# A change to a kernel

A Trainium2 kernel in raw Bass. Each change is traced through the code before it is run; then its result is given, and at the end why.

## The inputs

From the reference program:

~~~python
D_MODEL = 2048
BATCH = 1
SEQ = 256
DEPTH = 1
CTX_LEN = 256
GRID_W = 64
N_DIR = 2
D_MIX = D_MODEL
SSD_WIDTH = D_MIX // 2
GDN_WIDTH = D_MIX - SSD_WIDTH
SSD_HEAD_DIM = 64
SSD_HEADS = SSD_WIDTH // SSD_HEAD_DIM
SSD_GROUPS = 2
SSD_HEADS_PER_GROUP = SSD_HEADS // SSD_GROUPS
SSD_STATE = 128
SSD_CONV_DIM = SSD_WIDTH + 2 * SSD_GROUPS * SSD_STATE
GDN_HEAD_DIM = 128
GDN_HEADS = GDN_WIDTH // GDN_HEAD_DIM
GDN_CONV_DIM = 3 * GDN_WIDTH
CONV_K = 5
CHUNK = 128
EPS = 1e-6
OFF_XBC = D_MIX
OFF_DT = OFF_XBC + SSD_CONV_DIM
OFF_QKV = OFF_DT + N_DIR * SSD_HEADS
OFF_BETA = OFF_QKV + GDN_CONV_DIM
OFF_ALPHA = OFF_BETA + N_DIR * GDN_HEADS
IN_DIM = OFF_ALPHA + N_DIR * GDN_HEADS
DEPTH_2 = 2
ATTN_WIDTH = D_MODEL // 2
CONV_WIDTH = D_MODEL - ATTN_WIDTH
N_HEADS = 8
HEAD_DV = ATTN_WIDTH // N_HEADS
HEAD_DK = HEAD_DV // 2
N_CONV_GROUPS = 8
CONV_K_2 = 3
D_FF = 4 * D_MODEL
NUM_BUCKETS = 32
MAX_DISTANCE = 128
MAX_EXACT = NUM_BUCKETS // 2
Q_BLOCK = 128
NEG = -1e30
def setup_inputs(seed=0):
    out = dict(first_inputs(seed))
    for name, value in second_inputs(seed + 1).items():
        if name != "x":
            out[name + "_2"] = value
    return out
def setup_inputs(seed=0):
    import zlib
    import numpy as np
    out = dict(_drawn_inputs(seed))
    spreads = {}
    factors = {'conv_ssd_b': 4.064,
     'ssd_d': 2.739,
     'gdn_norm_w': 3.864,
     'q_norm_g_2': 7.083,
     'k_norm_g_2': 5.802,
     'lambda_q1_2': 2.673,
     'subln_g_2': 4.763}
    for name, (base, spread) in spreads.items():
        noise = np.random.default_rng([zlib.crc32(name.encode()), seed]).standard_normal(out[name].shape)
        drawn = base * np.exp(spread * noise) if base else spread * noise
        out[name] = jnp.asarray(drawn.astype(out[name].dtype))
    for name, factor in factors.items():
        out[name] = (out[name] * factor).astype(out[name].dtype)
    return out
~~~

## The kernel

This version passes the check below. Parts that the changes do not touch are left out, as marked.

~~~python
import math
import numpy as np
import concourse.bass as bass
from concourse import mybir
from contextlib import ExitStack
F32 = mybir.dt.float32
F32R = mybir.dt.float32r
ACT = mybir.ActivationFunctionType
ALU = mybir.AluOpType
AX = mybir.AxisListType
ds = bass.ds
P = 128
D = 2048
KT = D // P
L = 256
T = 512
C = T // P
ROW = 64
HG = 8
# ... lines 20 to 25 stand in the diff
DK = 64
BUCKETS = 32
# ... lines 28 to 35 stand in the diff
U_WOUT = U_SSD + 2 * TS
# ... lines 37 to 46 stand in the diff
N_CONST = KEEP + (6 + 2 * LEVELS) * P
DIST = 384
# ... lines 49 to 69 left out
    def put(name, k, a):
        at = CONST[name] + k * P
        out[:, at:at + P] = a
# ... lines 73 to 90 left out
def bucket_rows():
# ... lines 92 to 96 left out
    large = exact + (ratio * np.float32(BUCKETS - exact)).astype(np.int32)
# ... lines 98 to 103 stand in the diff
        self.n = c + i * (4 * groups)
        self.raw = c % RAW
        self.turn = c // RAW + i * groups
        self.slot = c % SPL
        self.bank = c % 2
    def ahead(self, k):
        return Unit(self.c + k, self.i, self.groups)
class Chain:
    def __init__(self, eng, sem):
        self.eng, self.sem, self.base, self.n = eng, sem, 0, 0
    def begin(self, i, per, start=0):
        self.before, self.per = self.base + self.n, per
        self.base, self.n = i * per + (self.before - start * per), 0
    def end(self, turns):
        assert self.n == self.per, f"{self.n} counted instructions in a turn, not {self.per}"
        self.base, self.n = self.before + turns * self.per, 0
    def add(self, instruction):
        instruction.then_inc(self.sem, 1)
        self.n += 1
    def wait(self):
        self.eng.wait_ge(self.sem, self.base + self.n)
    def link(self, instruction):
        self.add(instruction)
        self.wait()
def build(nc, stream, x_dram, const_dram, bucket_dram, par_dram, rel_dram, out_dram, scratch):
    ctx = ExitStack()
    with ctx:
        def sem(name):
            return ctx.enter_context(nc.semaphore(name))
        arena = ctx.enter_context(nc.sbuf_tensor("arena", [P, 53200], F32))
        top = {"at": 0}
        def put(name, cols, dt=F32, at=None):
            if at is None:
                at = top["at"]
                top["at"] = at + 4 * cols
            assert at + 4 * cols <= 4 * 53200, (name, at + 4 * cols - 4 * 53200)
            assert at % 32 == 0, (name, at)
            return nc.alloc_sbuf_tensor_at(name, [P, cols], dt, offset=ARENA0 + at)
        ARENA0 = nc.sbuf_base - 4 * 53200
        raw = [put(f"raw{r}", D) for r in range(RAW)]
        w_hi = [put(f"w_hi{s}", D, F32R) for s in range(SPL)]
        w_lo = [put(f"w_lo{s}", D, F32R) for s in range(SPL)]
        a_hi = put("a_hi", KT * T, F32R)
        a_lo = put("a_lo", KT * T, F32R)
        X_RES = top["at"]
# ... lines 149 to 151 left out
        by_dist = put("by_dist", DIST, at=4 * (RAW * D + 2 * SPL * D + 2 * KT * T + 16 + DIST))
        keep = put("keep", KEEP)
# ... lines 154 to 159 stand in the diff
        wk_s = put("wk_s", TS * 80)
        scans = top["at"]
        xr = put("xr", KT * T)
# ... lines 163 to 175 stand in the diff
        top["at"] = scans
        g_pad = [put(f"g_pad{j}", w) for j, w in enumerate((272, 528, 528))]
        g_acc = [put(f"g_acc{j}", w, at=X_RES + 4 * a) for j, (w, a) in enumerate(((264, 0), (520, 264), (520, 784)))]
# ... lines 179 to 204 left out
        s_C = put("s_C", 8 * P)
# ... lines 206 to 211 stand in the diff
        h_lo = put("h_lo", KT * L, F32R)
        mo = put("mo", KT * L, at=shared + 4 * KT * L)
        bias = put("bias", 2 * HEADS * L, at=4 * (RAW * D + 2 * SPL * D + KT * L))
# ... lines 215 to 232 left out
        psum = [ctx.enter_context(nc.psum_tensor(f"bank{k}", [P, 512], F32)) for k in range(8)]
        def K(name, k=0, w=P):
            at = CONST[name] + k * P
            return keep[:, at:at + w] if at < KEEP else masks[:, at - KEEP:at - KEEP + w]
        def par(name, k=0, w=1):
            at = PAR[name][0]
            return pars[:, ds(at + k, w)] if not isinstance(k, int) else pars[:, at + k:at + k + w]
# ... lines 240 to 247 stand in the diff
            vn_mm vn_ready s_mm s_ready o_mm osq_ready oss o_rs head_done bc_pad bc_conv bc_ready b_turned
# ... lines 249 to 254 left out
        S = {n: sem(n) for n in names}
        def split_act(act, u):
            act.wait_ge(raw_ready[u.raw], (u.turn + 1) * 16)
            if u.c >= SPL:
                act.wait_ge(unit_done, u.n - SPL + 1)
            act.copy(w_hi[u.slot][:], raw[u.raw][:]).then_inc(hi_ready, 1)
# ... lines 261 to 277 stand in the diff
            acc = psum[u.bank][:, 0:n]
            first, final = (order[0], order[-1]) if order else (0, KT - 1)
            for k in order or range(*part):
                if comes and k in comes[1]:
                    pe.wait_ge(comes[0], comes[1][k])
                wh, wl = (w[u.slot][:, k * P:(k + 1) * P] for w in (w_hi, w_lo))
                pe.matmul(acc, wh, lo[:, k, 0:n], start=(k == first), stop=False)
                pe.matmul(acc, wl, hi[:, k, 0:n], start=False, stop=False)
                last = pe.matmul(acc, wh, hi[:, k, 0:n], start=False, stop=(k == final))
            if part[1] == KT:
                last.then_inc(unit_done, 1)
        u_hi3, u_lo3 = (a[:].rearrange("p (k t) -> p k t", t=T) for a in (a_hi, a_lo))
        y_hi3, y_lo3 = (a[:, 0:KT * L].rearrange("p (k t) -> p k t", t=L) for a in (a_hi, a_lo))
        h_hi3, h_lo3 = (a[:].rearrange("p (k t) -> p k t", t=L) for a in (h_hi, h_lo))
        def leave(eng, k):
            eng.drain().then_inc(S["left"], 1)
            eng.wait_ge(S["left"], 4 * k)
        def d3(ap, n):
            return ap.rearrange("p (a b) -> p a b", b=n)
# ... lines 297 to 302 left out
        def bc(ap2, n):
            return ap2.unsqueeze(2).broadcast_to([P, ap2.shape[1], n])
# ... lines 305 to 307 left out
        def tiles(eng, g, per, body, own=None):
            if g == 0:
                with eng.Fori(0, 2) as i:
                    if own:
                        own.begin(i, per)
                    for t in range(2):
                        body(i, t, True)
                if own:
                    own.end(2)
            else:
                for t in range(4, TS):
                    body(0, t, t + 1 < TS)
# ... lines 320 to 330 left out
        def _(sp):
# ... lines 332 to 349 stand in the diff
                sp.dma_start(out_dram[q * 512:(q + 1) * 512, :].rearrange("(k p) t -> p k t", p=P),
                             d3(x_res[:, q * 4 * L:(q + 1) * 4 * L], L)).then_inc(S["out_done"], 16)
            sp.wait_ge(S["out_done"], 64)
            sp.wait_ge(S["rel_out"], 32)
        @block.gpsimd
        def _(pool):
            own = Chain(pool, S["pool_own"])
# ... lines 357 to 383 stand in the diff
            with pool.Fori(0, HG) as i:
                pool.wait_ge(S["s_ready"], i * 6 + 1)
                pool.tensor_copy(g_w[:], wk_g[:, ds(i * 48, 48)]).then_inc(S["gw_ready"], 1)
                pool.wait_ge(S["l_ready"], i + 1)
                for level in range(LEVELS):
# ... lines 389 to 392 left out
                    for d in range(2):
                        m = pool.tensor_tensor(d3(g_M[level % 2][:, d * 512:d * 512 + 512], P),
# ... lines 395 to 408 stand in the diff
            for e in range(1 + 2 * LAYERS):
# ... lines 410 to 414 left out
                src, ready, at = (mo, S["mo_ready"], 0) if e == 0 else (x_res, S["sx_upd"], (e - 1) * KT)
# ... lines 416 to 435 left out
        def _(pe):
# ... lines 437 to 447 left out
            pe.wait_ge(S["ld_par"], 32)
# ... lines 449 to 486 stand in the diff
                        unit_mm(pe, Unit(U_GDN + 4 + j, i), u_hi3, u_lo3, T if j in (1, 2) else L, part=(k0, k1))
# ... lines 488 to 531 left out
                for step in range(4):
# ... lines 533 to 549 left out
                    for d in range(2):
# ... lines 551 to 554 left out
                        if step < 3:
                            mm(psum[2 + d][:, 0:P], g_ke[:, b * P:(b + 1) * P], v, start=True, stop=True).then_inc(S["s_mm"], 1)
                        if step >= 2:
                            a = d * 2 + c
                            m = mm(psum[4][:, c * P:(c + 1) * P], v, g_A[:, a * P:(a + 1) * P],
                                   start=False, stop=(step == 3), skip_group_check=True)
                m.then_inc(S["o_mm"], 1)
# ... lines 562 to 573 stand in the diff
            unit_mm(pe, Unit(U_SSD + 1), u_hi3, u_lo3, L)
# ... lines 575 to 581 left out
            for g in range(2):
                def tile(i, t, more):
# ... lines 584 to 598 left out
# ... lines 599 to 604 stand in the diff
                        for c in range(2):
                            o = psum[7][e * 64:e * 64 + 64, c * P:(c + 1) * P]
                            for d in range(2):
# ... lines 608 to 611 left out
                                m = mm(o, s_H[:, s:s + 64], s_C[:, b * P:(b + 1) * P], start=False, stop=(d == 1),
                                       skip_group_check=True)
                    m.then_inc(S["y_mm"], 1)
                tiles(pe, g, 0, tile)
                pe.wait_ge(S["grp_sq"], g + 1)
# ... lines 617 to 623 stand in the diff
            pe.wait_ge(S["turned_ready"], 16)
            for k in range(8):
                if k >= 6:
                    pe.wait_ge(S["flip_read"], k - 5)
                mm(psum[2 + k % 6][:], K("flip"), turned[:, k * 512:(k + 1) * 512], start=True, stop=True).then_inc(S["flip_mm"], 1)
# ... lines 629 to 707 left out
        def _(act):
            own = Chain(act, S["act_own"])
            f = act.activation
            def root(out, in_, tmp, scale, last, bias=None):
                own.link(f(tmp, in_, ACT.Ln, bias=EPS_C, scale=scale))
# ... lines 713 to 761 stand in the diff
                bank = psum[v.bank]
                m = act.copy(rows4(g_pad[j][:, 2:PADW]), d3(bank[:, 0:L], ROW))
                if j:
                    m = act.copy(g_pad[j][:, PADW:PADW + L], bank[:, L:T])
                m.then_inc(S["pad_ready"], 1)
                split_act(act, v.ahead(2))
# ... lines 768 to 774 left out
            def head(i, more):
# ... lines 776 to 819 left out
                f(g_X[:, 0:L], psum[4][:, 0:L], ACT.Square).then_inc(S["osq_ready"], 1)
# ... lines 821 to 828 stand in the diff
            act.preload_act_table_set(LOG_EXP)
            with act.Fori(0, HG - 1) as i:
                own.begin(i, 3)
# ... lines 832 to 838 stand in the diff
                act.wait_ge(unit_done, u.n + 1)
# ... lines 840 to 873 left out
            for g in range(2):
                def tile(i, t, more):
# ... lines 876 to 878 left out
                    f(s_C[:, T:2 * T], psum[4][:], ACT.Exp).then_inc(S["s_exp"], 1)
# ... lines 880 to 883 left out
# ... lines 884 to 890 stand in the diff
            act.dma_start(d3(x_res[:], L), x_dram[:, 0:L].rearrange("(k p) t -> p k t", p=P)).then_inc(S["x_loaded"], 16)
            def projected4(i):
                for j in range(4):
                    u = Unit(U_WOUT + j, i)
                    act.wait_ge(unit_done, u.n + 1)
                    act.copy(mo[:, ds(i * (4 * L) + j * L, L)], psum[u.bank][:, 0:L]).then_inc(S["mo_ready"], 1)
# ... lines 897 to 921 left out
            for l in range(LAYERS):
# ... lines 923 to 987 left out
                for kind, q in MLP_ORDER:
                    def turn_(i, j):
                        u = Unit(c + j, i)
                        if kind == "up":
                            at = (l * FQ + q) * KT + j + 1
                            act.wait_ge(unit_done, u.n + 1)
                            f(hbuf[:, (j % 2) * L:(j % 2) * L + L], psum[u.bank][:, 0:L], ACT.Relu).then_inc(S["relu_ready"], 1)
                            split_act(act, u.ahead(2))
# ... lines 996 to 1004 stand in the diff
            own = Chain(dve, S["dve_own"])
            tt, ts, stt = dve.tensor_tensor, dve.tensor_scalar, dve.scalar_tensor_tensor
            def conv(pad, acc, n, weight):
                own.link(ts(acc[:, 0:n], pad[:, 0:n], weight(0), None, ALU.mult))
                for k in range(1, TAPS):
                    m = stt(acc[:, 0:n], pad[:, k:k + n], weight(k), acc[:, 0:n], ALU.mult, ALU.add)
# ... lines 1011 to 1042 stand in the diff
            dve.wait_ge(S["sm_soft"], 1)
# ... lines 1044 to 1049 stand in the diff
                b = d3(psum[3][:, d * 192:d * 192 + 192], 48)
                dve.tensor_copy(cum3[:, :, d * 16:d * 16 + 16], b[:, :, d * 16:d * 16 + 16])
# ... lines 1052 to 1057 stand in the diff
                return wk_g[:].rearrange("p (h k d c) -> p h k d c", k=6, d=2, c=C)[:, :, kind]
# ... lines 1059 to 1064 left out
            for d in range(2):
# ... lines 1066 to 1068 left out
                tt(head_cols(3)[:, :, d], by_head(tm3[:, :, 64:80])[:, :, d], by_head(exp3[:, :, 32:48])[:, :, d], ALU.mult)
# ... lines 1070 to 1090 stand in the diff
                for d in range(2):
# ... lines 1092 to 1150 left out
                dve.wait_ge(S["o_rs"], i + 1)
# ... lines 1152 to 1166 stand in the diff
                dve.wait_ge(S["bc_pad"], j + 1)
                if j:
                    dve.wait_ge(S["bc_ready"], j)
                conv(s_pad, s_acc, 520 if j < 2 else 262,
                     lambda k: par("conv_ssd", (8 + j) * TAPS + k)).then_inc(S["bc_conv"], 1)
            def conv_tile(i, t):
# ... lines 1173 to 1178 stand in the diff
            for g in range(2):
                def tile(i, t, more):
# ... lines 1181 to 1191 left out
# ... lines 1192 to 1197 stand in the diff
                    for d in range(2):
# ... lines 1199 to 1221 left out
                    dve.wait_ge(S["y_mm"], i * 2 + (t + 1))
# ... lines 1223 to 1234 stand in the diff
                tt(a_lo[:, x], x_res[:, x], a_hi[:, x], ALU.subtract).then_inc(S["y_ready"], 1)
            lam = d3(par("lam", 0, LAYERS * 4 * DK), DK)
            own.link(tt(d3(b_s[:, 0:4 * DK], DK), lam[:, 0:8:2], lam[:, 1:8:2], ALU.mult))
            dve.tensor_reduce(small[:, 16:20], d3(b_s[:, 0:4 * DK], DK), AX.X, ALU.add).then_inc(S["lam_d"], 1)
# ... lines 1239 to 1265 left out
                def low(g):
                    dve.wait_ge(S["h_hi_ready"], e * 8 + g + 1)
                    tt(h_lo[:, g * T:(g + 1) * T], hbuf[:, (g % 2) * T:(g % 2) * T + T], h_hi[:, g * T:(g + 1) * T],
                       ALU.subtract).then_inc(S["h_ready2"], 1)
# ... lines 1270 to 1279 left out
            for l in range(LAYERS):
# ... lines 1281 to 1345 left out
                def add_to_x(i, c, j, signal):
                    u = Unit(c + j, i)
                    dve.wait_ge(unit_done, u.n + 1)
                    x = x_res[:, ds(i * (4 * L) + j * L, L)]
# ... lines 1350 to 1356 stand in the diff
# ... lines 1357 to 1360 left out
                for kind, q in MLP_ORDER:
                    def turn_(i, j):
                        if kind == "up":
# ... lines 1364 to 1367 left out
                            tt(a_lo[:, tile], hbuf[:, (2 + j % 2) * L:(3 + j % 2) * L], a_hi[:, tile], ALU.subtract
# ... lines 1369 to 1375 stand in the diff
def run(eng, turn, last):
    with eng.Fori(0, 3 if last else 4) as i:
        for j in range(4):
            turn(i, j)
    if last:
        for j in range(4):
            turn(3, j)
# ... lines 1383 to 1385 left out
def kernel(**inputs):
# ... lines 1387 to 1397 left out
    z, x, bc = columns(w_in[:, 0:2048]), columns(w_in[:, xbc:xbc + 1024]), columns(w_in[:, xbc + 1024:dt])
# ... lines 1399 to 1413 left out
    stream = np.concatenate(parts)
# ... lines 1415 to 1418 left out
    def par(name, v):
        at, w = PAR[name]
        assert v.shape == (P, w), (name, v.shape)
        pars[:, at:at + w] = v
# ... lines 1423 to 1456 left out
    scratch = [nc.dram_tensor("by_distance", (2 * HEADS, DIST), F32, kind="Internal").ap(),
               nc.dram_tensor("bias_table", (P, 2 * HEADS * L), F32, kind="Internal").ap()]
# ... lines 1459 to 1461 left out
~~~

## The check

Each version is built for the chip and then run in the instruction-level simulator with its race detector on. The run must end, and the outputs must be finite and agree with the reference within bounds. A version can fail by a data race, a semaphore race, a deadlock, NaN or inf, wrong values, a read of memory that it has not written, or a refusal by the build. The simulator fills memory that was never written with NaN and refuses most reads of bytes that still belong to an earlier tile.

## Change 1, to the kernel above

~~~diff
--- before.py
+++ after.py
@@ -20,6 +20,7 @@
 TS = 8
 TAPS = 5
 EPS = 1e-6
+SMALL_AT = 7776
 BIG = 1e30
 LEVELS = 7
 HEADS = 8
@@ -28,8 +29,9 @@
 LAYERS = 2
 LOG_EXP = "natural_log_exp_and_others"
 FQ = 4
+N_GATE = 16
 U_ADA = 0
-U_SMALL = 48
+U_SMALL = 48 - N_GATE
 U_GDN = U_SMALL + 1
 U_BC = U_GDN + 4 * HG
 U_SSD = U_BC + 4
@@ -37,10 +39,12 @@
 U_LAYER = U_WOUT + KT
 N_IN2 = 6 * HEADS
 N_LAYER = N_IN2 + KT + 2 * FQ * KT
-N_UNITS = U_LAYER + LAYERS * N_LAYER
+N_SEQ = U_LAYER + LAYERS * N_LAYER
+N_UNITS = N_SEQ + N_GATE
 RAW = 4
 SPL = 2
-EARLY = 8
+PAIRS = 4
+GATE_ROW = 32
 CONST = {"ident": 0, "ones": P, "flip": 2 * P, "blk": 3 * P, "sel": 4 * P}
 KEEP = 4 * P + 8
 CONST.update({"tri": KEEP, "pos": KEEP + 2 * P, "neg": KEEP + 4 * P, "level": KEEP + 6 * P})
@@ -98,6 +102,12 @@
     bucket = np.where(n < exact, n, np.minimum(large, BUCKETS - 1))
     bucket = np.where(dist < 0, BUCKETS, bucket)
     return (np.arange(BUCKETS + 1)[:, None] == bucket[None, :]).astype(np.float32)
+def ada_group(g):
+    return g // 2 + (4 if g % 2 == 0 else 0)
+def stream_row(n):
+    if not isinstance(n, int):
+        return n + N_GATE
+    return ada_group(n // 4) * 4 + n % 4 if n < U_SMALL else n + N_GATE
 class Unit:
     def __init__(self, c, i=0, groups=1):
         self.c, self.i, self.groups = c, i, groups
@@ -154,6 +164,7 @@
         pars = put("pars", (N_PAR + 7) // 8 * 8)
         mods = put("mods", 96)
         cols = put("cols", 8)
+        cs = put("cs", 2 * KT)
         shared = top["at"]
         masks = put("masks", N_CONST - KEEP)
         wk_g = put("wk_g", HG * 48)
@@ -163,13 +174,12 @@
         xsq = put("xsq", 2 * T)
         rs1 = put("rs1", T)
         ln1 = put("ln1", T)
-        mrow = put("mrow", 512)
-        cs = put("cs", 2 * KT)
+        mrow = [put(f"mrow{k}", 512, at=X_RES + 4 * (1536 + 512 * k)) for k in range(2)]
         c4 = put("c4", 4 * KT, F32R)
         coef = put("coef", 2 * KT)
-        top["at"] = scans
-        sm = put("sm", T)
-        sm_e = put("sm_e", T)
+        sm = put("sm", T, at=X_RES + 4 * 3072)
+        sm_e = put("sm_e", T, at=X_RES + 4 * 3584)
+        top["at"] = scans + 4 * SMALL_AT
         tm = put("tm", C * P)
         gcum, gtot, gend, gexp, gdec = (put(n, C * 48) for n in ("gcum", "gtot", "gend", "gexp", "gdec"))
         gmul = put("gmul", 8)
@@ -206,6 +216,8 @@
         s_H = put("s_H", 6 * P)
         s_y = put("s_y", L)
         s_r = put("s_r", L)
+        gate_raw = [put("gate_raw0", 1024, at=shared + 4 * 6 * P), put("gate_raw1", 1024)]
+        gate_acc = put("gate_acc", 512, at=shared + 4 * (6 * P + 1024))
         top["at"] = shared
         h_hi = put("h_hi", KT * L, F32R)
         turned = put("turned", KT * L, at=shared)
@@ -240,8 +252,11 @@
         IDENT, ONES = K("ident"), K("ones")
         EPS_C, QS_C, ONE_C, ZERO_C = (cols[:, k:k + 1] for k in range(4))
         raw_ready = [sem(f"raw_ready{r}") for r in range(RAW)]
+        ld_x = [sem(f"ld_x{r}") for r in range(4)]
+        gate_in = [sem(f"gate_in{r}") for r in range(2)]
         hi_ready, lo_ready, unit_done = sem("hi_ready"), sem("lo_ready"), sem("unit_done")
-        names = """ld_par ld_x ld_masks ld_rel half_hi cols_set c_silu c_ready sq1 x_sq x_sq_used ss1 rs1_ready xr_ready
+        names = """ld_par ld_masks ld_rel cols_set c_silu c_ready sq0 sq0_used x_sq x_sq_used ss1 rs1_ready coef_set shift_set
+            gate_used gate_mm
             mrow_ready ada_cols u_f32 u_hi u_ready sm_lin sm_soft sm_mul sm_beta sm_turned tm_ready sm_sums
             sm_cum sm_exp left pads_set pad_ready conv_done gw_ready g_rows g_ss sq_ready gr_ready kn_ready gram
             dpre dexp tok_used l_ready aq_ready m_ready x_mm xp_ready first_ut uu_mm ut_ready nw_mm nw_ready
@@ -261,17 +276,6 @@
         def split_dve(dve, u):
             dve.wait_ge(hi_ready, u.n + 1)
             dve.tensor_tensor(w_lo[u.slot][:], raw[u.raw][:], w_hi[u.slot][:], ALU.subtract).then_inc(lo_ready, 1)
-        def split_act_halves(act, u):
-            act.wait_ge(raw_ready[u.raw], (u.turn + 1) * 16)
-            if u.c >= SPL:
-                act.wait_ge(unit_done, u.n - SPL + 1)
-            act.copy(w_hi[u.slot][:, 0:D // 2], raw[u.raw][:, 0:D // 2]).then_inc(S["half_hi"], 1)
-            act.copy(w_hi[u.slot][:, D // 2:D], raw[u.raw][:, D // 2:D]).then_inc(hi_ready, 1)
-        def split_dve_halves(dve, u):
-            for half, ready in ((slice(0, D // 2), S["half_hi"]), (slice(D // 2, D), hi_ready)):
-                dve.wait_ge(ready, u.n + 1)
-                m = dve.tensor_tensor(w_lo[u.slot][:, half], raw[u.raw][:, half], w_hi[u.slot][:, half], ALU.subtract)
-            m.then_inc(lo_ready, 1)
         def unit_mm(pe, u, hi, lo, n, comes=None, order=None, part=(0, KT)):
             if part[0] == 0:
                 pe.wait_ge(lo_ready, u.n + 1)
@@ -332,18 +336,18 @@
             def load(n, r, wait):
                 if wait is not None:
                     sp.wait_ge(lo_ready, wait)
-                sp.dma_start(raw[r][:], stream[ds(n, 1) if not isinstance(n, int) else slice(n, n + 1)]
+                at = stream_row(n)
+                sp.dma_start(raw[r][:], stream[ds(at, 1) if not isinstance(at, int) else slice(at, at + 1)]
                              .rearrange("a p m -> p (a m)")).then_inc(raw_ready[r], 16)
-            for n in range(RAW):
-                load(n, n, None)
-            for r in range(RAW):
-                load(RAW + r, r, r + 1)
+            for r in range(4):
                 sp.dma_start(d3(xr[:, r * 4 * T:(r + 1) * 4 * T], T),
-                             x_dram[r * 512:(r + 1) * 512, :].rearrange("(k p) t -> p k t", p=P)).then_inc(S["ld_x"], 16)
-            with sp.Fori(2, N_UNITS // RAW) as i:
+                             x_dram[r * 512:(r + 1) * 512, :].rearrange("(k p) t -> p k t", p=P)).then_inc(ld_x[r], 16)
+            for n in range(U_SMALL + RAW):
+                load(n, n % RAW, n - RAW + 1 if n >= RAW else None)
+            with sp.Fori(U_SMALL // RAW + 1, N_SEQ // RAW) as i:
                 for r in range(RAW):
                     load(i * RAW + r, r, i * RAW + (r - RAW + 1))
-            for n in range(N_UNITS // RAW * RAW, N_UNITS):
+            for n in range(N_SEQ // RAW * RAW, N_SEQ):
                 load(n, n % RAW, n - RAW + 1)
             for q in range(4):
                 sp.wait_ge(S["x_final"], 4 * (q + 1))
@@ -357,27 +361,14 @@
             pool.dma_start(relb[0:BUCKETS, :], rel_dram).then_inc(S["ld_rel"], 16)
             pool.dma_start(onehot[0:BUCKETS + 1, :], bucket_dram).then_inc(S["ld_rel"], 16)
             pool.memset(relb[BUCKETS:BUCKETS + 1, :], -BIG).then_inc(S["rel_set"], 1)
-            pool.dma_start(masks[:], const_dram[:, KEEP:N_CONST]).then_inc(S["ld_masks"], 16)
             pool.wait_ge(S["rel_set"], 1)
             pool.memset(EPS_C, EPS)
             pool.memset(QS_C, -0.5 * math.log(HG * 16))
             pool.memset(ONE_C, 1.0)
             pool.memset(ZERO_C, 0.0).then_inc(S["cols_set"], 1)
-            own.add(pool.memset(xsq[:, T:2 * T], 0.0))
-            pool.wait_ge(S["ld_x"], 64)
-            with pool.Fori(0, KT) as i:
-                own.begin(i, 2)
-                x = xr[:, ds(i * T, T)]
-                own.link(pool.tensor_tensor(xsq[:, 0:T], x, x, ALU.mult))
-                own.link(pool.tensor_tensor(xsq[:, T:2 * T], xsq[:, T:2 * T], xsq[:, 0:T], ALU.add))
-            own.end(KT)
-            pool.tensor_copy(xsq[:, 0:T], xsq[:, T:2 * T]).then_inc(S["sq1"], 1)
-            pool.wait_ge(S["rs1_ready"], 1)
-            with pool.Fori(0, KT) as i:
-                x = xr[:, ds(i * T, T)]
-                pool.tensor_tensor(x, x, rs1[:], ALU.mult).then_inc(S["xr_ready"], 1)
-            leave(pool, 1)
-            leave(pool, 2)
+            pool.wait_ge(S["ss1"], 1)
+            pool.dma_start(masks[:], const_dram[:, KEEP:N_CONST]).then_inc(S["ld_masks"], 16)
+            pool.wait_ge(S["u_ready"], KT)
             for j in range(3):
                 last = pool.memset(g_pad[j][:], 0.0)
             last.then_inc(S["pads_set"], 1)
@@ -395,14 +386,23 @@
                                                d3(g_L[:, d * 512:d * 512 + 512], P),
                                                over(K("level", d * LEVELS + level), 4), ALU.mult)
                     m.then_inc(S["m_ready"], 1)
-            leave(pool, 3)
+            leave(pool, 1)
             pool.memset(s_pad[:], 0.0).then_inc(S["pads_set"], 1)
+            def gate_load(i, t, h):
+                row = i * 4 + (GATE_ROW + t * 2 + h // 2)
+                src = stream[ds(row, 1) if not isinstance(row, int) else slice(row, row + 1), :,
+                             (h % 2) * 1024:(h % 2 + 1) * 1024]
+                pool.dma_start(gate_raw[h % 2][:], src.rearrange("a p m -> p (a m)")).then_inc(gate_in[h % 2], 16)
             for g in range(2):
                 def columns_of(i, t, more):
                     pool.wait_ge(S["h_ready"], i * 2 + (t + 1))
                     pool.tensor_copy(s_w[:], wk_s[:, ds(i * 160 + t * 80, 80)]).then_inc(S["sw_ready"], 1)
+                    for h in range(4):
+                        if not (isinstance(i, int) and t < 4) and not (t == 0 and h < 2):
+                            pool.wait_ge(S["gate_used"], i * 8 + (t * 4 + h - 1))
+                        gate_load(i, t, h)
                 tiles(pool, g, 0, columns_of)
-            leave(pool, 4)
+            leave(pool, 2)
             pool.wait_ge(S["rel_out"], 16)
             pool.dma_start(d3(turned[:], L), bass.AP(scratch[0].tensor, 0, [[1, P], [DIST, 2 * HEADS], [1, L]])
                            ).then_inc(S["turned_ready"], 16)
@@ -449,38 +449,48 @@
             pe.wait_ge(S["ld_rel"], 32)
             pe.wait_ge(S["rel_set"], 1)
             mm(psum[5][0:16, 0:DIST], relb[0:BUCKETS + 1, :], onehot[0:BUCKETS + 1, :], start=True, stop=True).then_inc(S["rel_mm"], 1)
+            for k in range(KT):
+                pe.wait_ge(S["sq0"], k + 1)
+                m = mm(psum[4][:], ONES, xsq[:, (k % 2) * T:(k % 2 + 1) * T], start=(k == 0), stop=(k == KT - 1))
+                m.then_inc(S["sq0_used" if k < KT - 1 else "ss1"], 1)
             pe.wait_ge(S["c_ready"], 1)
-            def modulation(i):
+            def to_columns(g):
+                pe.wait_ge(S["mrow_ready"], g + 1)
+                if g >= 2:
+                    pe.wait_ge(S["shift_set" if g % 2 else "coef_set"], g // 2)
+                for j in range(4):
+                    at = ada_group(g) * 8 + j * 2
+                    m = mm(psum[3 + 2 * (g % 2)][:, at:at + 2], mrow[g % 2][0:4, j * P:(j + 1) * P], K("sel", 0, 2)[0:4, :],
+                           start=True, stop=True)
+                m.then_inc(S["ada_cols"], 1)
+            for g in range(2 * PAIRS):
                 for q in range(4):
-                    u = Unit(q, i)
+                    u = Unit(4 * g + q)
                     for w, ready in ((w_hi, hi_ready), (w_lo, lo_ready)):
                         pe.wait_ge(ready, u.n + 1)
                         for k in range(4):
-                            m = mm(psum[2][0:4, :], c4[:, (q * 4 + k) * 4:(q * 4 + k) * 4 + 4], w[u.slot][:, k * 512:(k + 1) * 512],
+                            m = mm(psum[6 + g % 2][0:4, :], c4[:, (q * 4 + k) * 4:(q * 4 + k) * 4 + 4],
+                                   w[u.slot][:, k * 512:(k + 1) * 512],
                                    start=(q + k == 0 and w is w_hi), stop=(q * 4 + k == 15 and w is w_lo))
                     m.then_inc(unit_done, 1)
-                pe.wait_ge(S["mrow_ready"], i + 1)
-                for j in range(4):
-                    m = mm(psum[3][:, ds(i * 8 + j * 2, 2)], mrow[0:4, j * P:(j + 1) * P], K("sel", 0, 2)[0:4, :],
-                           start=True, stop=True)
-                m.then_inc(S["ada_cols"], 1)
-            with pe.Fori(0, EARLY) as i:
-                modulation(i)
-            pe.wait_ge(S["sq1"], 1)
-            mm(psum[4][:], ONES, xsq[:, 0:T], start=True, stop=True).then_inc(S["ss1"], 1)
-            with pe.Fori(EARLY, 12) as i:
-                modulation(i)
+                    if q == 2 and g:
+                        to_columns(g - 1)
+            to_columns(2 * PAIRS - 1)
+            def first_unit(j):
+                unit_mm(pe, Unit(U_GDN + j), u_hi3, u_lo3, T if j in (1, 2) else L)
             unit_mm(pe, Unit(U_SMALL), u_hi3, u_lo3, T, comes=(S["u_ready"], {k: k + 1 for k in range(KT)}))
-            leave(pe, 1)
+            first_unit(0)
             pe.wait_ge(S["sm_beta"], 1)
             turn(2, [sm_e[:, c * P:(c + 1) * P] for c in range(C)]).then_inc(S["sm_turned"], 1)
+            first_unit(1)
             pe.wait_ge(S["tm_ready"], 1)
             pe.wait_ge(S["ld_masks"], 16)
             log = d3(tm[:], P)[:, :, 0:48]
             for d in range(2):
                 mm(d3(psum[3][:, d * 192:d * 192 + 192], 48), K("tri", d), log, start=True, stop=True)
             mm(d3(psum[4][:, 0:192], 48), ONES, log, start=True, stop=True).then_inc(S["sm_sums"], 1)
-            leave(pe, 2)
+            first_unit(2)
+            first_unit(3)
             def head(i, more):
                 def ahead(j, k0, k1):
                     if more:
@@ -562,12 +572,10 @@
                 pe.wait_ge(S["osq_ready"], i + 1)
                 mm(psum[5][:, 0:L], ONES, g_X[:, 0:L], start=True, stop=True).then_inc(S["oss"], 1)
                 ahead(3, 14, KT)
-            for j in range(4):
-                unit_mm(pe, Unit(U_GDN + j), u_hi3, u_lo3, T if j in (1, 2) else L)
             with pe.Fori(0, HG - 1) as i:
                 head(i, True)
             head(HG - 1, False)
-            leave(pe, 3)
+            leave(pe, 1)
             for j in range(4):
                 unit_mm(pe, Unit(U_BC + j), u_hi3, u_lo3, T if j < 2 else L)
             unit_mm(pe, Unit(U_SSD), u_hi3, u_lo3, T)
@@ -599,6 +607,13 @@
                     m.then_inc(S["st_mm"], 1)
                     if more:
                         unit_mm(pe, nxt.ahead(1), u_hi3, u_lo3, L)
+                    if t % 2:
+                        pe.wait_ge(S["gate_used"], i * 8 + (t * 4 + 4))
+                        for j in range(4):
+                            at = L + 4 * (t // 2) + j
+                            m = mm(psum[7][:, ds(i * 4 + at, 1)] if not isinstance(i, int) else psum[7][:, at:at + 1],
+                                   gate_acc[:, j * P:(j + 1) * P], ONES[:, 0:1], start=True, stop=True, skip_group_check=True)
+                        m.then_inc(S["gate_mm"], 1)
                     pe.wait_ge(S["s_mc_ready"], i * 2 + (t + 1))
                     pe.wait_ge(S["h_ready"], i * 2 + (t + 2))
                     for e in range(2):
@@ -617,7 +632,7 @@
                 for k in range(4):
                     m = mm(psum[7][:, 0:L], ONES, s_M[:, k * L:(k + 1) * L], start=(k == 0), stop=(k == 3))
                 m.then_inc(S["grp_ss"], 1)
-            leave(pe, 4)
+            leave(pe, 2)
             quarters = (S["y_ready"], {4 * q: q + 1 for q in range(4)})
             for j in range(4):
                 unit_mm(pe, Unit(U_WOUT + j), y_hi3, y_lo3, L, None if j else quarters)
@@ -713,49 +728,6 @@
                 f(out, tmp, ACT.Exp, bias=ZERO_C if bias is None else bias, scale=-0.5).then_inc(S[last], 1)
             act.dma_start(keep[:], const_dram[:, 0:KEEP]).then_inc(S["ld_par"], 16)
             act.dma_start(pars[:, 0:N_PAR], par_dram).then_inc(S["ld_par"], 16)
-            act.wait_ge(S["ld_par"], 32)
-            act.wait_ge(S["cols_set"], 1)
-            own.link(f(cs[:], par("c", 0, 2 * KT), ACT.Silu))
-            act.copy(d3(c4[:], 4)[:, :, 0:2], d3(cs[:], 2)).then_inc(S["c_silu"], 1)
-            split_act_halves(act, Unit(0))
-            split_act_halves(act, Unit(1))
-            act.preload_act_table_set(LOG_EXP)
-            act.wait_ge(S["rel_copy"], 1)
-            act.dma_start(scratch[0], by_dist[0:16, :]).then_inc(S["rel_out"], 16)
-            def modulation(i):
-                for q in range(4):
-                    u = Unit(q, i)
-                    act.wait_ge(unit_done, u.n + 1)
-                    if q == 3:
-                        act.copy(mrow[0:4, :], psum[2][0:4, :]).then_inc(S["mrow_ready"], 1)
-                    split_act_halves(act, u.ahead(2))
-            with act.Fori(0, EARLY) as i:
-                modulation(i)
-            act.wait_ge(S["ss1"], 1)
-            root(rs1[:], psum[4][:], ln1[:], 1.0 / D, "rs1_ready")
-            with act.Fori(EARLY, 12) as i:
-                modulation(i)
-            for k in range(KT):
-                act.wait_ge(S["u_f32"], k + 1)
-                act.copy(a_hi[:, k * T:(k + 1) * T], xr[:, k * T:(k + 1) * T]).then_inc(S["u_hi"], 1)
-            leave(act, 1)
-            act.wait_ge(S["sm_lin"], 1)
-            own.link(f(sm_e[:], sm[:], ACT.Abs))
-            own.link(f(sm_e[:], sm_e[:], ACT.Exp, scale=-1.0))
-            f(gmul[:, 0:1], par("a_log"), ACT.Exp)
-            f(sm_e[:], sm_e[:], ACT.Ln, bias=ONE_C).then_inc(S["sm_soft"], 1)
-            split_act(act, Unit(U_SMALL + 2))
-            act.wait_ge(S["sm_mul"], 1)
-            f(sm_e[64:96, :], sm[64:96, :], ACT.Exp, scale=-1.0).then_inc(S["sm_beta"], 1)
-            act.wait_ge(S["sm_turned"], 1)
-            act.copy(tm[:], psum[2][:]).then_inc(S["tm_ready"], 1)
-            act.wait_ge(S["sm_cum"], 1)
-            f(gexp[:], gcum[:], ACT.Exp)
-            f(gdec[:], gtot[:], ACT.Exp)
-            f(gend[:], gend[:], ACT.Exp).then_inc(S["sm_exp"], 1)
-            leave(act, 2)
-            act.wait_ge(S["pads_set"], 1)
-            act.wait_ge(S["rel_out"], 16)
             def padded(u, j):
                 v = u.ahead(j)
                 act.wait_ge(unit_done, v.n + 1)
@@ -821,8 +793,61 @@
                 act.preload_act_table_set(LOG_EXP)
                 act.wait_ge(S["oss"], i + 1)
                 root(g_M[0][:, L:2 * L], psum[5][:, 0:L], g_M[0][:, 0:L], 1.0 / P, "o_rs")
-            for j in range(3):
-                padded(Unit(U_GDN), j)
+            act.wait_ge(S["cols_set"], 1)
+            for k in range(KT):
+                if k % 4 == 0:
+                    act.wait_ge(ld_x[k // 4], 16)
+                if k >= 2:
+                    act.wait_ge(S["sq0_used"], k - 1)
+                f(xsq[:, (k % 2) * T:(k % 2 + 1) * T], xr[:, k * T:(k + 1) * T], ACT.Square).then_inc(S["sq0"], 1)
+            act.wait_ge(S["ld_par"], 32)
+            own.link(f(cs[:], par("c", 0, 2 * KT), ACT.Silu))
+            act.copy(d3(c4[:], 4)[:, :, 0:2], d3(cs[:], 2)).then_inc(S["c_silu"], 1)
+            split_act(act, Unit(0))
+            split_act(act, Unit(1))
+            act.preload_act_table_set(LOG_EXP)
+            act.wait_ge(S["ss1"], 1)
+            root(rs1[:], psum[4][:], ln1[:], 1.0 / D, "rs1_ready")
+            act.wait_ge(S["rel_copy"], 1)
+            act.dma_start(scratch[0], by_dist[0:16, :]).then_inc(S["rel_out"], 16)
+            def modulation_row(g):
+                act.wait_ge(unit_done, 4 * g + 4)
+                act.copy(mrow[g % 2][0:4, :], psum[6 + g % 2][0:4, :]).then_inc(S["mrow_ready"], 1)
+            def high(k):
+                act.wait_ge(S["u_f32"], k + 1)
+                act.wait_ge(S["shift_set"], k // 4 + 1)
+                for v in range(2):
+                    x = slice(k * T + v * L, k * T + (v + 1) * L)
+                    m = f(a_hi[:, x], xr[:, x], ACT.Identity, bias=mods[:, 2 * k + v:2 * k + v + 1])
+                m.then_inc(S["u_hi"], 1)
+            for n in range(2, U_SMALL + 2):
+                split_act(act, Unit(n))
+                if n % 4 == 1 and n > 4:
+                    modulation_row(n // 4 - 1)
+                k = (n - 12) // 8 * 4 + n % 4
+                if n >= 12 and n % 8 >= 4:
+                    high(k)
+            for k in range(KT - 4, KT):
+                high(k)
+            act.wait_ge(S["sm_lin"], 1)
+            split_act(act, Unit(U_SMALL + 2))
+            own.link(f(sm_e[:], sm[:], ACT.Abs))
+            own.link(f(sm_e[:], sm_e[:], ACT.Exp, scale=-1.0))
+            f(gmul[:, 0:1], par("a_log"), ACT.Exp)
+            f(sm_e[:], sm_e[:], ACT.Ln, bias=ONE_C).then_inc(S["sm_soft"], 1)
+            act.wait_ge(S["sm_mul"], 1)
+            f(sm_e[64:96, :], sm[64:96, :], ACT.Exp, scale=-1.0).then_inc(S["sm_beta"], 1)
+            act.wait_ge(S["pads_set"], 1)
+            act.wait_ge(S["rel_out"], 16)
+            padded(Unit(U_GDN), 0)
+            act.wait_ge(S["sm_turned"], 1)
+            act.copy(tm[:], psum[2][:]).then_inc(S["tm_ready"], 1)
+            padded(Unit(U_GDN), 1)
+            act.wait_ge(S["sm_cum"], 1)
+            f(gexp[:], gcum[:], ACT.Exp)
+            f(gdec[:], gtot[:], ACT.Exp)
+            f(gend[:], gend[:], ACT.Exp).then_inc(S["sm_exp"], 1)
+            padded(Unit(U_GDN), 2)
             for j in range(3):
                 m = silu(0, 0, j)
             own.link(m)
@@ -832,7 +857,7 @@
                 head(i, True)
             own.end(HG - 1)
             head(HG - 1, False)
-            leave(act, 3)
+            leave(act, 1)
             act.wait_ge(S["pads_set"], 2)
             for j in range(4):
                 u = Unit(U_BC + j)
@@ -884,7 +909,7 @@
                 f(s_M[:], x_res[:, g * 4 * L:(g + 1) * 4 * L], ACT.Square).then_inc(S["grp_sq"], 1)
                 act.wait_ge(S["grp_ss"], g + 1)
                 root(s_y[:], psum[7][:, 0:L], s_r[:], 1.0 / 512, "grp_rs")
-            leave(act, 4)
+            leave(act, 2)
             for q in range(4):
                 act.copy(a_hi[:, q * 1024:(q + 1) * 1024], x_res[:, q * 1024:(q + 1) * 1024]).then_inc(S["y_hi"], 1)
             act.wait_ge(S["y_ready"], 4)
@@ -996,9 +1021,9 @@
                             act.wait_ge(S["sq_relu"], i * 4 + at)
                             tile = i * (4 * L) + ((q % 2) * KT + j) * L
                             act.copy(a_hi[:, ds(tile, L)], hbuf[:, (2 + j % 2) * L:(3 + j % 2) * L]).then_inc(S["hi_relu"], 1)
-                        elif not isinstance(i, int) or u.c + i * 4 + 2 < N_UNITS:
+                        elif not isinstance(i, int) or u.c + i * 4 + 2 < N_SEQ:
                             split_act(act, u.ahead(2))
-                    run(act, turn_, c + KT == N_UNITS)
+                    run(act, turn_, c + KT == N_SEQ)
                     c += KT
         @block.vector
         def _(dve):
@@ -1011,32 +1036,56 @@
                     if k < TAPS - 1:
                         own.link(m)
                 return m
+            def conv_head(i, h, j):
+                dve.wait_ge(S["pad_ready"], i * 3 + (h * 3 + j + 1))
+                conv(g_pad[j], g_acc[j], 520 if j else 262,
+                     lambda k: par("conv_gdn", i * TAPS + ((j * HG + h) * TAPS + k))).then_inc(S["conv_done"], 1)
             dve.wait_ge(S["c_silu"], 1)
             tt(d3(c4[:], 4)[:, :, 2:4], d3(cs[:], 2), d3(c4[:], 4)[:, :, 0:2], ALU.subtract).then_inc(S["c_ready"], 1)
             dve.wait_ge(S["rel_mm"], 1)
             dve.tensor_copy(by_dist[0:16, :], psum[5][0:16, 0:DIST]).then_inc(S["rel_copy"], 1)
-            split_dve_halves(dve, Unit(0))
-            split_dve_halves(dve, Unit(1))
-            with dve.Fori(0, 12) as i:
-                for q in range(4):
-                    split_dve_halves(dve, Unit(q + 2, i))
-            dve.wait_ge(S["ada_cols"], 12)
-            dve.wait_ge(S["xr_ready"], KT)
-            own.link(tt(d3(mods[:], 2), d3(psum[3][:, 0:96], 2), bc(par("b_ada", 0, 48), 2), ALU.add))
-            own.link(stt(d3(coef[:], 2), d3(mods[:, 32:64], 2), 1.0, bc(par("pre", 0, KT), 2), ALU.add, ALU.mult))
+            split_dve(dve, Unit(0))
+            split_dve(dve, Unit(1))
+            def coefs(p):
+                dve.wait_ge(S["ada_cols"], 2 * p + 1)
+                x = slice(32 + 8 * p, 40 + 8 * p)
+                tt(d3(mods[:, x], 2), d3(psum[3][:, x], 2), bc(par("b_ada", 16 + 4 * p, 4), 2), ALU.add).then_inc(S["coef_set"], 1)
+                dve.wait_ge(S["coef_set"], p + 1)
+                own.link(stt(d3(coef[:, 8 * p:8 * p + 8], 2), d3(mods[:, x], 2), 1.0, bc(par("pre", 4 * p, 4), 2),
+                             ALU.add, ALU.mult))
+            def shifts(p):
+                dve.wait_ge(S["ada_cols"], 2 * p + 2)
+                x = slice(8 * p, 8 * p + 8)
+                tt(d3(mods[:, x], 2), d3(psum[5][:, x], 2), bc(par("b_ada", 4 * p, 4), 2), ALU.add).then_inc(S["shift_set"], 1)
+                dve.wait_ge(S["shift_set"], p + 1)
+            def scaled(k):
+                for v in range(2):
+                    x = xr[:, k * T + v * L:k * T + (v + 1) * L]
+                    m = stt(x, x, coef[:, 2 * k + v:2 * k + v + 1], rs1[:, v * L:(v + 1) * L], ALU.mult, ALU.mult)
+                m.then_inc(S["u_f32"], 1)
             def low(k):
                 dve.wait_ge(S["u_hi"], k + 1)
-                tt(a_lo[:, k * T:(k + 1) * T], xr[:, k * T:(k + 1) * T], a_hi[:, k * T:(k + 1) * T],
-                   ALU.subtract).then_inc(S["u_ready"], 1)
-            for k in range(KT):
                 for v in range(2):
-                    x = xr[:, k * T + v * L:k * T + (v + 1) * L]
-                    m = ts(x, x, coef[:, 2 * k + v:2 * k + v + 1], mods[:, 2 * k + v:2 * k + v + 1], ALU.mult, ALU.add)
-                m.then_inc(S["u_f32"], 1)
-                if k:
-                    low(k - 1)
-            low(KT - 1)
-            leave(dve, 1)
+                    x = slice(k * T + v * L, k * T + (v + 1) * L)
+                    m = stt(a_lo[:, x], xr[:, x], mods[:, 2 * k + v:2 * k + v + 1], a_hi[:, x], ALU.add, ALU.subtract)
+                m.then_inc(S["u_ready"], 1)
+            for n in range(2, U_SMALL + 2):
+                split_dve(dve, Unit(n))
+                if n == 7:
+                    dve.wait_ge(S["rs1_ready"], 1)
+                if n % 8 == 7:
+                    coefs(n // 8)
+                if n % 8 == 3 and n > 8:
+                    shifts(n // 8 - 1)
+                if n >= 8 and n % 8 < 4 and n < U_SMALL:
+                    scaled((n // 8 - 1) * 4 + n % 8)
+                if n >= 13 and (n - 13) % 8 < 4:
+                    low((n - 13) // 8 * 4 + (n - 13) % 8)
+            for k in range(KT - 4, KT):
+                scaled(k)
+            shifts(PAIRS - 1)
+            for k in range(KT - 4, KT):
+                low(k)
             dve.wait_ge(unit_done, U_SMALL + 1)
             ts(sm[:], psum[0][:], par("sign"), par("dt_bias"), ALU.mult, ALU.add).then_inc(S["sm_lin"], 1)
             split_dve(dve, Unit(U_SMALL + 2))
@@ -1044,6 +1093,9 @@
             own.add(stt(sm[:], sm[:], 0.0, sm_e[:], ALU.max, ALU.add))
             own.link(tt(gmul[:, 1:2], gmul[:, 0:1], par("mul"), ALU.mult))
             ts(sm_e[:], sm[:], gmul[:, 1:2], None, ALU.mult).then_inc(S["sm_mul"], 1)
+            dve.wait_ge(S["ld_masks"], 16)
+            split_dve(dve, Unit(U_GDN + 2))
+            conv_head(0, 0, 0)
             dve.wait_ge(S["sm_sums"], 1)
             cum3, tot3, end3, exp3, dec3 = (d3(a[:], 48) for a in (gcum, gtot, gend, gexp, gdec))
             for d in range(2):
@@ -1052,6 +1104,8 @@
                 own.add(dve.tensor_copy(cum3[:, :, 32 + d * 8:40 + d * 8], b[:, :, 32 + d * 8:40 + d * 8]))
             own.link(dve.tensor_copy(gtot[:], psum[4][:, 0:192]))
             tt(gend[:], gtot[:], gcum[:], ALU.subtract).then_inc(S["sm_cum"], 1)
+            split_dve(dve, Unit(U_GDN + 3))
+            conv_head(0, 0, 1)
             dve.wait_ge(S["sm_exp"], 1)
             tm3 = d3(tm[:], P)
             def head_cols(kind, k=0):
@@ -1070,21 +1124,15 @@
                 for kind, a in ((0, tm3[:, :, 0:32]), (1, cum3[:, :, 0:32]), (2, tm3[:, :, 96:128]), (4, dec3[:, :, 0:32])):
                     dve.tensor_copy(tile_cols(kind, d), by_tile(a, d))
                 tt(tile_cols(3, d), by_tile(tm3[:, :, 96:128], d), by_tile(end3[:, :, 0:32], d), ALU.mult)
-            leave(dve, 2)
             dve.memset(g_S[:, 0:P], 0.0).then_inc(S["head_done"], 1)
             dve.memset(g_S[:, P:2 * P], 0.0).then_inc(S["tile_done"], 1)
             dve.memset(g_vn[:, 0:P], 0.0).then_inc(S["s_ready"], 1)
             dve.memset(g_vn[:, P:2 * P], 0.0).then_inc(S["h_ready"], 1)
-            dve.wait_ge(S["ld_masks"], 16)
             def col(kind, d, c):
                 k = kind * 8 + d * 4 + c
                 return g_w[:, k:k + 1]
             def cols4(kind, d):
                 return g_w[:, kind * 8 + d * 4:kind * 8 + d * 4 + 4]
-            def conv_head(i, h, j):
-                dve.wait_ge(S["pad_ready"], i * 3 + (h * 3 + j + 1))
-                conv(g_pad[j], g_acc[j], 520 if j else 262,
-                     lambda k: par("conv_gdn", i * TAPS + ((j * HG + h) * TAPS + k))).then_inc(S["conv_done"], 1)
             def head(i, more):
                 u = Unit(U_GDN, i)
                 dve.wait_ge(S["g_rows"], i + 1)
@@ -1152,15 +1200,14 @@
                 own.link(stt(g_vn[:], psum[4][:, 0:L], par("gdn_norm"), g_M[0][:, L:2 * L], ALU.mult, ALU.mult))
                 z = x_res[:, ds(i * L + HG * L, L)]
                 tt(z, z, g_vn[:], ALU.mult).then_inc(S["head_done"], 1)
-            for j in range(3):
-                split_dve(dve, Unit(U_GDN + j + 2))
-                conv_head(0, 0, j)
+            split_dve(dve, Unit(U_GDN + 4))
+            conv_head(0, 0, 2)
             with dve.Fori(0, HG - 1) as i:
                 own.begin(i, 13)
                 head(i, True)
             own.end(HG - 1)
             head(HG - 1, False)
-            leave(dve, 3)
+            leave(dve, 1)
             dve.wait_ge(S["pads_set"], 2)
             for j in range(4):
                 split_dve(dve, Unit(U_BC + j + 2))
@@ -1173,6 +1220,20 @@
                 dve.wait_ge(S["sx_pad"], i * 2 + (t + 1))
                 conv(s_pad, s_acc, 520, lambda k: par("conv_ssd", i * (2 * TAPS) + (t * TAPS + k))).then_inc(S["sx_conv"], 1)
                 split_dve(dve, Unit(U_SSD + 2 * t + 2, i))
+            def gate_sums(i, t):
+                for h in range(4):
+                    dve.wait_ge(gate_in[h % 2], i * 64 + 16 * (2 * t + h // 2 + 1))
+                    for k in range(2):
+                        kt = (t % 2) * 8 + h * 2 + k
+                        w, c = gate_raw[h % 2][:, k * 512:(k + 1) * 512], cs[:, 2 * kt:2 * kt + 1]
+                        if kt == 0:
+                            m = ts(gate_acc[:], w, c, None, ALU.mult)
+                        else:
+                            m = stt(gate_acc[:], w, c, gate_acc[:], ALU.mult, ALU.add)
+                        if k == 0:
+                            own.link(m)
+                    m.then_inc(S["gate_used"], 1)
+                    dve.wait_ge(S["gate_used"], i * 8 + (4 * t + h + 1))
             dve.wait_ge(S["bc_ready"], 4)
             conv_tile(0, 0)
             dve.wait_ge(S["bc_tok"], 1)
@@ -1192,6 +1253,7 @@
                     for d in range(2):
                         m = tt(d3(s_de[:, d * T:(d + 1) * T], 64), d3(psum[2][:], 64), bc(s_w[:, 48 + d * 8:56 + d * 8], 64), ALU.mult)
                     m.then_inc(S["s_de_ready"], 1)
+                    gate_sums(i, t)
                     for d in range(2):
                         tt(d3(s_dt[:, d * L:(d + 1) * L], 64), d3(psum[2][:, 0:L], 64), bc(s_w[:, 32 + d * 8:36 + d * 8], 64), ALU.mult)
                     dve.wait_ge(S["st_mm"], i * 2 + (t + 1))
@@ -1223,12 +1285,14 @@
                     own.link(stt(s_y[:], s_x[t % 2][:, 0:L], par("skip", i * 2 + t), psum[7][:, 0:L], ALU.mult, ALU.add))
                     z = x_res[:, ds(i * (2 * L) + t * L, L)]
                     tt(z, z, s_y[:], ALU.mult).then_inc(S["tile_done"], 1)
-                tiles(dve, g, 2 * 11, tile, own)
+                tiles(dve, g, 2 * 15, tile, own)
                 dve.wait_ge(S["grp_rs"], g + 1)
                 for k in range(4):
                     x = x_res[:, (g * 4 + k) * L:(g * 4 + k + 1) * L]
                     stt(x, x, par("ssd_norm", g * 4 + k), s_y[:], ALU.mult, ALU.mult)
-            leave(dve, 4)
+            dve.wait_ge(S["gate_mm"], 4)
+            tt(mods[:, 64:96:2], psum[7][:, L:L + KT], par("b_ada", 32, KT), ALU.add)
+            leave(dve, 2)
             for q in range(4):
                 dve.wait_ge(S["y_hi"], q + 1)
                 x = slice(q * 1024, (q + 1) * 1024)
@@ -1350,7 +1414,7 @@
                     m = tt(x, x, psum[u.bank][:, 0:L], ALU.add)
                     if signal:
                         m.then_inc(S[signal], 1)
-                    if not isinstance(i, int) or u.c + i * 4 + 2 < N_UNITS:
+                    if not isinstance(i, int) or u.c + i * 4 + 2 < N_SEQ:
                         split_dve(dve, u.ahead(2))
                 with dve.Fori(0, KT // 4) as i:
                     for j in range(4):
@@ -1369,7 +1433,7 @@
                                ).then_inc(S["mlp_ready"], 1)
                         else:
                             add_to_x(i, c, j, None if q < 3 else "sx_upd" if l + 1 < LAYERS else "x_final")
-                    run(dve, turn_, c + KT == N_UNITS)
+                    run(dve, turn_, c + KT == N_SEQ)
                     c += KT
 def lam_init(l):
     return 0.8 - 0.6 * math.exp(-0.3 * l)
~~~

### Trace

1. Hunks in order.
- Constants: `U_SMALL` 48 to 32, `N_SEQ` split off `N_UNITS`, `PAIRS`, `GATE_ROW`, `SMALL_AT`.
- `ada_group` and `stream_row` map units to stream rows.
- Layout: `cs` before `shared`; `mrow` doubled and `sm`, `sm_e` inside X_RES; `tm` and the `g*` sums at scans+7776; `gate_raw`, `gate_acc`.
- Semaphores: `ld_x[4]`, `gate_in[2]`, `sq0`, `sq0_used`, `coef_set`, `shift_set`, `gate_used`, `gate_mm`; the halves go.
- SP: load order. Pool: squares removed, masks later, gate loads, two `leave` calls instead of four.
- PE: squares in bank 4, modulation in banks 6/7, columns in 3/5, first units early, gate columns in bank 7.
- ACT and DVE: the matching code, `2 * 15` in `tiles`.

2. Constants: U_GDN=33, U_BC=65, U_SSD=69, U_WOUT=85, U_LAYER=101, N_LAYER=48+16+128=192, N_SEQ=485, N_UNITS=501. The old total was 117+384=501, so the stream's length stands. Every later unit moves by 16, so raw, slot and bank parities are kept. Row of unit 32 is 48 and of unit 484 is 500. Units 0..31 read ada groups 4,0,5,1,6,2,7,3; rows 32..47 remain for the gate.

3. SP: static n=0..35, then `Fori(9, 121)` gives 36..483, then 484. The wait `n - RAW + 1` frees the same ring slot. Each `ld_x[r]` carries one DMA and a wait for 16. Closed.

4. Squares: ACT writes half k%2 after `sq0_used` k-1; PE waits `sq0` k+1. For k=2 the wait is 1, for k=15 it is 14, and PE gives `sq0_used` for k=0..14 and `ss1` at 15. Bank 4 is one group with `start=(k == 0)`. ACT's `root` waits `ss1`. DVE waits `rs1_ready` before it rewrites xr, so ACT's reads of xr are behind it.

5. Could the modulation deadlock? First trips: ACT n=5 splits, then row 0 waits `unit_done` 4. PE calls `to_columns(0)` after unit 6. DVE n=7 waits `ada_cols` 1; unit 6 needs only splits of n=6. Then n=11 `shifts(0)` waits 2, given after unit 10. ACT n=12 `high(0)` needs `u_f32` 1 (DVE n=8) and `shift_set` 1 (DVE n=11). DVE n=13 `low(0)` needs `u_hi` 1 (ACT n=12).
Middle: `scaled(4..7)` at 16..19, `shifts(1)` at 19, `high(4..7)` at 20..23, `low(4..7)` at 21..24.
Last: `coefs(3)` at n=31 waits 7, after unit 30; ACT row 7 falls at n=33; `to_columns(7)` gives 8; the trailing loops finish 12..15. No cycle.

6. Reuse of banks and rows: bank 6 is rewritten by group g+2, whose first unit needs a split of unit 4g+8 that ACT issues after row g at n=4g+5. `mrow[g%2]` is rewritten after `unit_done` 4g+12, past `to_columns(g)` on PE. Bank 3 is rewritten at g=2 after `coef_set` 1, bank 5 at g=3 after `shift_set` 1. Bank 5's earlier distance table is copied by DVE before the split of unit 0. The columns agree: g=2p writes 32+8p, g=2p+1 writes 8p, with biases 16+4p and 4p.

7. Values: `high` rounds xr+shift with ACT `Identity` and a per-partition bias; `low` computes (xr+shift)-a_hi. `scaled` multiplies by coef and rs1, with coef linked before it. The ScalarE activations page of the Trainium skill counts the cheap functions, identity's kind, as present in every table set, so the preloaded set serves.

8. Overlays. sm at X_RES+3072 and sm_e at 3584 lie beyond mrow (1536..2560), by_dist (400..784) and g_acc (0..1304). tm spans 7776..8288 of scans, the sums end at 9248, gmul at 9256; these cover the tail of xr, xsq and the start of rs1. ACT writes gmul after `sm_lin`, which DVE gives after its last `scaled`; tm comes later. Pool clears g_pad after `u_ready` 16, behind all reads of xr. g_acc covers by_dist, but `padded` first waits `rel_out` 16. Whether g buffers pass 7776 stands in lines left out.

9. Removed `leave` 1 and 2: what replaces them? Unit 34 writes bank 0, last read by DVE for `sm_lin`; PE has waited `sm_beta`. Unit 35 writes bank 1, read by `padded(0)`; its split follows that copy on ACT and `lo_ready` 36 follows the split. Unit 36 writes bank 0 after `padded(1)` likewise. Banks 3 and 4 are read before `split_dve(U_GDN + 3)`, which unit 36 needs. Bank 2 is covered by `tm_ready`. wk_g reaches Pool through `s_ready`, after the column writes on DVE.
Order of waits: ACT does padded 0, tm, padded 1, `sm_cum`, padded 2; DVE does split 35, conv 0, `sm_sums`, `sm_cum`, split 36, conv 1, `sm_exp`. Each wait is met by something earlier on another engine. The `left` counts are 4 and 8 with four engines.

10. Gate loads. Pool, load N=8i+4t+h, waits `gate_used` N-1, which frees load N-2. At i=1, t=0, h<2 no such wait is made. Does that overwrite live data? Pool first waits `h_ready` 3; PE's wait for `i * 2 + (t + 2)` after `st_mm` points to that increment in DVE's tile after `st_mm`, behind `gate_sums`. The increment itself is left out; the printed order closes it.
`gate_in[h%2]`: two DMAs a tile, 32 per tile, 64 per i; t=4, h=0 waits 144 = 128+16. Correct.
gate_raw0 and gate_acc cover masks columns 768..2304, the level masks, read only by Pool in the head loop before `leave(pool, 1)`.

11. Gate sums. kt=(t%2)*8+h*2+k covers 0..15 over two tiles, row 32+4i+2t+h//2 matches. The k=0 op is linked and k=1 is awaited through `gate_used`. Four links a tile raise 11 to 15, as `2 * 15` says. gate_acc is overwritten at the next even tile, after DVE's wait on `y_mm`, which PE gives after the gate matmuls; the Trainium skill's TensorE page says matmuls complete in program order.

12. Bank 7. Could the gate's `start=True` spoil y? The PSUM page of the Trainium skill says first_mm clears bits, not data, across the bank. The gate matmuls stand before the y loop of the same tile and after DVE's linked read of the previous y, because PE waits `gate_used` of this tile. Later y and group sums use columns 0..L and leave 256..271 intact. The columns are L+4(t//2)+4i+j: 0..15 filled once. DVE reads them after `gate_mm` 4 and after `grp_rs`, with ACT's read done and PE held at `leave(pe, 2)`. The odd gate columns of mods stay unwritten; any readers of them would be in lines left out, and the gated output holds only the first L tokens.

13. Space: gate_raw1 adds 1024 columns in the SSD region and cs 32; the total cannot be formed from the printed lines. Byte offsets are multiples of 32 (7776*4=31104=972*32).

14. Forecast: no fault follows. The riskiest new access is the gate column write to bank 7 beside y, closed by `pe.wait_ge(S["gate_used"], i * 8 + (t * 4 + 4))`. The remaining doubt is in hidden layout and the hidden readers of mods. The version should pass.

Verdict before the run: it passes the check (chance of passing: 80 in 100).

### Result

The version passed the check. It also gave the right result on a Trainium2 chip.

## Why change 1 passed

A near version failed with a data race:

~~~text
RaceCondition: Single-core race (core 0)
WRITE(mrow0_75) without proper synchronization with prior op READ(by_dist_62) that updates rel_out to 16, but this WRITE only waited on rel_out >= 0. The prior op is SDMA packets on HWDGE queue of Activation (qActDynamicHW) engines 0,1,2,3,4,5,6,7,8,9,10,11,12,13,14,15 (#2 on engine 0).
Prior Instruction I-10453 : ACT DMACopy wait:S[rel_copy]>=1 out=[dt.float32@by_distance_set:[[384, 16], [1, 384]]] in=[dt.float32@by_dist_62_set:[[384, 16], [1, 384]]] queue=qActDynamicHW mode=Copy oob_is_err=True cce_op=AluOpType.bypass single_packet=False ant_dge_precooked=True  update:S[rel_out]+=16
[cut]
~~~

From that version to this one (the hunks that bear on the fault; 4 others are left out):

~~~diff
--- before.py
+++ after.py
@@ -175,5 +175,5 @@
         rs1 = put("rs1", T)
         ln1 = put("ln1", T)
-        mrow = [put(f"mrow{k}", 512, at=X_RES + 4 * 2048 * k) for k in range(2)]
+        mrow = [put(f"mrow{k}", 512, at=X_RES + 4 * (1536 + 512 * k)) for k in range(2)]
         c4 = put("c4", 4 * KT, F32R)
         coef = put("coef", 2 * KT)
~~~

The easiest break is moving `mrow` into the X_RES area, where the distance table lives. `X_RES` is `top["at"]` after `raw`, `w_hi`, `w_lo`, `a_hi` and `a_lo`: 8192+4096+4096+8192+8192 = 32768 columns. `by_dist` starts at 32768+16+384, so it holds X_RES columns 400 to 784.

In this version `mrow` starts at `X_RES + 4 * (1536 + 512 * k)`, giving 1536 to 2048 and 2048 to 2560, clear of the table. In the near version `X_RES + 4 * 2048 * k` put `mrow0` at 0 to 512, sharing columns 400 to 512 on partitions 0 to 3.

There ACT queues the DMA that reads `by_dist` (`rel_out` += 16) and then `modulation_row(0)` copies into `mrow[0]`. The message names that pair: the write "only waited on rel_out >= 0". ACT issued both, but issuing a DMA does not finish its read. The DMA page of the Trainium skill gives the full completion count as the ordering available, and ACT first waits on `rel_out` before `padded(Unit(U_GDN), 0)`. That same wait keeps the later `g_acc` writes off the table.

Before the change `mrow` stood in the `scans` area, away from the table. The near version was not run on a chip.

The trace in hindsight. Step 8 lists the deciding ranges, `mrow` (1536..2560) and `by_dist` (400..784), and cites the `rel_out` 16 wait for `g_acc`. It never asks whether the `mrow` copy could meet the pending DMA read, so the nearest risk is closed by its numbers only; step 14 instead calls bank 7 riskiest.

Step 10 (the `h_ready` increment), step 8 (whether the g buffers pass 7776), step 12 (readers of the odd gate columns of `mods`) and step 13 (the space total) rested on left-out lines. The build settles the space doubt, and the simulator pass finds no race at the first two; the right result leaves no harm from the odd columns.

To carry over. When a change moves a buffer over an area that a DMA still reads, compute both column ranges from the base offset. If they overlap, look for a wait on that DMA's completion semaphore before the new write, even when one engine issues both.
